# A change to a kernel

A Trainium2 kernel in Tile. Each change is traced through the code before it is run; then its result is given, and at the end why.

## The inputs

From the reference program:

~~~python
D_MODEL = 2048
BATCH = 1
SEQ = 512
DEPTH = 1
RMS_EPS = 1e-6
PLE_DIM = 256
SSD_HEAD_DIM = 64
SSD_INNER = D_MODEL
SSD_HEADS = SSD_INNER // SSD_HEAD_DIM
SSD_GROUPS = 4
SSD_STATE = 128
SSD_BC = SSD_GROUPS * SSD_STATE
SSD_CHUNK = 256
CONV_K = 4
CONV_CH = SSD_INNER + 2 * SSD_BC
POOL_WINDOWS = (2, 4, 8, 16)
POOL_WIDTH = D_MODEL
POOL_GROUPS = len(POOL_WINDOWS)
POOL_GROUP_W = POOL_WIDTH // POOL_GROUPS
ATTN_PATTERNS = ((128, 1), (512, 4), (2048, 16))
ATTN_HEAD_DIM = 128
ATTN_HEADS_PER_GROUP = 4
ATTN_HEADS = ATTN_HEADS_PER_GROUP * len(ATTN_PATTERNS)
ATTN_QKV_W = ATTN_HEADS * ATTN_HEAD_DIM
ATTN_OUT = ATTN_HEADS_PER_GROUP * ATTN_HEAD_DIM
ATTN_BLOCK = 128
N_BRANCHES = 3
IN_SIZES = (SSD_INNER, CONV_CH, SSD_HEADS,
            POOL_WIDTH, POOL_WIDTH,
            ATTN_QKV_W, ATTN_QKV_W, ATTN_QKV_W,
            ATTN_OUT,
            N_BRANCHES * D_MODEL)
N_IN = sum(IN_SIZES)
IN_SPLITS = tuple(int(s) for s in np.cumsum(IN_SIZES)[:-1])
~~~

The reference program's inputs, by name, type and shape:

~~~text
x: float32 [1, 512, 2048]
p: float32 [1, 1, 512, 256]
norm_g: float32 [1, 2048]
w_in: float32 [1, 2048, 20512]
conv_w: float32 [1, 4, 3072]
conv_b: float32 [1, 3072]
dt_bias: float32 [1, 32]
a_log: float32 [1, 32]
d_skip: float32 [1, 32]
ssd_norm_g: float32 [1, 2048]
w_br_ssd: float32 [1, 2048, 2048]
pool_w: float32 [1, 4, 512, 512]
pool_scale: float32 [1, 2048]
w_br_pool: float32 [1, 2048, 2048]
q_norm_g: float32 [1, 128]
k_norm_g: float32 [1, 128]
w_br_attn: float32 [1, 512, 2048]
w_out: float32 [1, 2048, 2048]
ple_norm_g: float32 [1, 2048]
w_ple_gate: float32 [1, 2048, 2048]
w_ple_proj: float32 [1, 256, 2048]
~~~

## The kernel

This version passes the check below.

~~~python
from collections import deque
from contextlib import ExitStack
import concourse.bass as bass
import concourse.tile as tile
from concourse import mybir
from concourse.masks import make_identity
from concourse._compat import with_exitstack
F32 = mybir.dt.float32
F32R = mybir.dt.float32r
AF = mybir.ActivationFunctionType
ALU = mybir.AluOpType
AX = mybir.AxisListType
PSUM = bass.MemoryType.PSUM
DRAM = bass.MemoryType.DRAM
L = 512
D = 2048
NT = 54
EPS = 1e-6
NEG = -3e38
SCALE = 128.0 ** -0.5
Z_SSD, XBC, BM, CM, DT = 0, 2048, 4096, 4608, 5120
U_POOL, Z_POOL, QO, KO, VO, Z_ATT, GATES = 5152, 7200, 9248, 10784, 12320, 13856, 14368
WINDOWS = (2, 4, 8, 16)
DIL = (1, 4, 4)
@with_exitstack
def hybrid_kernel(ctx: ExitStack, tc: tile.TileContext, x, p, norm_g, w_in, conv_w, conv_b, dt_bias, a_log,
                  d_skip, ssd_norm_g, w_br_ssd, pool_w, pool_scale, w_br_pool, q_norm_g, k_norm_g, w_br_attn,
                  w_out, ple_norm_g, w_ple_gate, w_ple_proj, out):
    nc = tc.nc
    V, A, G, PE = nc.vector, nc.scalar, nc.gpsimd, nc.tensor
    x, out = x[0], out[0]
    p, w_in, conv_w = p[0, 0], w_in[0], conv_w[0]
    w_br_ssd, pool_w, w_br_pool, w_br_attn = w_br_ssd[0], pool_w[0], w_br_pool[0], w_br_attn[0]
    w_out, w_ple_gate, w_ple_proj = w_out[0], w_ple_gate[0], w_ple_proj[0]
    const = ctx.enter_context(tc.tile_pool(name="const", bufs=1))
    big = ctx.enter_context(tc.tile_pool(name="big", bufs=2))
    tp = ctx.enter_context(tc.tile_pool(name="tp", bufs=NT))
    wp = ctx.enter_context(tc.tile_pool(name="wp", bufs=3))
    psum = ctx.enter_context(tc.tile_pool(name="psum", bufs=3, space=PSUM))
    dram = ctx.enter_context(tc.tile_pool(name="dram", bufs=1, space=DRAM))
    ctx.enter_context(tc.manual_schedule())
    def T(name="t", dtype=F32):
        return tp.tile([128, L], dtype, name=name, tag="t")
    def PS():
        return psum.tile([128, L], F32, name="ps", tag="s", bufs=3)
    def PG():
        return psum.tile([128, L], F32, name="pg", tag="g", bufs=5)
    def rows(t):
        return slice(t * 128, (t + 1) * 128)
    tasks, other = deque(), deque()
    now = {"t": 0}
    def step(q):
        while q:
            try:
                next(q[0])
                return
            except StopIteration:
                q.popleft()
    def tick():
        now["t"] += 1
        step(tasks)
        step(other)
    def flush():
        while tasks or other:
            tick()
    def fresh(t0, n):
        while now["t"] < t0 + n:
            yield
    plan, raws, parts = [], {}, {}
    state = {"dma": 0, "split": 0}
    EARLY = 6
    def load(n):
        while state["dma"] <= n and state["dma"] < len(plan):
            src, k, c = plan[state["dma"]]
            t = wp.tile([128, k, c], F32, name="raw", tag="raw", bufs=2)
            nc.sync.dma_start(out=t, in_=src.rearrange("(k p) c -> p k c", p=128))
            raws[state["dma"]] = t
            state["dma"] += 1
    def split(n):
        while state["split"] <= n and state["split"] < len(plan):
            i = state["split"]
            load(i)
            r = raws.pop(i)
            _, k, c = plan[i]
            if c == 32:
                hl = wp.tile([128, k, 2 * c], F32R, name="hi", tag="hi")
                A.copy(hl[:, :, 0:c], r)
                V.tensor_sub(hl[:, :, c:], r, hl[:, :, 0:c].bitcast(F32))
                parts[i] = hl
            else:
                hi = wp.tile([128, k, c], F32R, name="hi", tag="hi")
                lo = wp.tile([128, k, c], F32R, name="lo", tag="lo")
                A.copy(hi, r)
                (G if 1 < i < EARLY else V).tensor_tensor(lo, r, hi.bitcast(F32), op=ALU.subtract)
                parts[i] = (hi, lo)
            state["split"] += 1
            load(i + 2)
    jobs = []
    def product(ps, lh, ll, rh, rl, first, last):
        PE.matmul(ps, lhsT=lh, rhs=rh, start=first, stop=False)
        PE.matmul(ps, lhsT=lh, rhs=rl, start=False, stop=False)
        PE.matmul(ps, lhsT=ll, rhs=rh, start=False, stop=last)
    def job_a(w, c0, kn, xk, evac, pre=None, post=None):
        es = []
        for e in range(kn // 2):
            plan.append((w[e * 256:(e + 1) * 256, c0:c0 + L], 2, L))
            es.append(len(plan) - 1)
        def run():
            ps = {}
            for e, idx in enumerate(es):
                split(idx + (1 if idx < 4 else 2))
                hi, lo = parts.pop(idx)
                for t in range(4):
                    if e == 0:
                        ps[t] = PG()
                    for k in range(2):
                        kt = 2 * e + k
                        xh, xl = xk(kt, t)
                        product(ps[t], xh, xl, hi[:, k], lo[:, k], kt == 0, kt == kn - 1)
                if e == len(es) - 1:
                    for t in range(4):
                        evac(t, ps[t])
                    if post:
                        post()
                tick()
        jobs.append((pre, run))
    def job_b(w, c0, kn, xk, evac, pre=None, post=None, tiles=2):
        es = []
        for e in range(kn // 4):
            plan.append((w[e * 512:(e + 1) * 512, c0:c0 + tiles * 128], 4, tiles * 128))
            es.append(len(plan) - 1)
        def run():
            ps = {}
            for e, idx in enumerate(es):
                split(idx + 2)
                hi, lo = parts.pop(idx)
                for n in range(tiles):
                    if e == 0:
                        ps[n] = PG()
                    for k in range(4):
                        kt = 4 * e + k
                        xh, xl = xk(kt)
                        product(ps[n], hi[:, k, rows(n)], lo[:, k, rows(n)], xh, xl, kt == 0, kt == kn - 1)
                if e == len(es) - 1:
                    for n in range(tiles):
                        evac(n, ps[n])
                    if post:
                        post()
                tick()
        jobs.append((pre, run))
    def hook(f):
        jobs.append((f, lambda: None))
    ident = const.tile([128, 128], F32, name="ident")
    make_identity(nc, ident)
    cols = const.tile([128, 188], F32, name="cols")
    SG, PSC, PLG, CB, QK, CW, DSK = 0, 16, 32, 48, 72, 76, 172
    small = const.tile([128, 160], F32, name="small")
    small_at = {"n": 0}
    def sm(n):
        a = small_at["n"]
        small_at["n"] += n
        assert small_at["n"] <= 160
        return small[:, a:a + n]
    ss16, rt16 = sm(16), sm(16)
    ss16b, rt16b = sm(16), sm(16)
    scr16, scr16b = sm(16), sm(16)
    def rsqrt(dst, src, tmp, inv_n):
        V.tensor_scalar(src, src, inv_n, EPS, op0=ALU.mult, op1=ALU.add)
        A.activation(tmp, src, AF.Sqrt)
        V.reciprocal(dst, tmp)
        V.tensor_mul(tmp, dst, dst)
        V.tensor_mul(tmp, tmp, src)
        V.tensor_scalar(tmp, tmp, -0.5, 1.5, op0=ALU.mult, op1=ALU.add)
        V.tensor_mul(dst, dst, tmp)
    def split_to(hi, lo, src):
        A.copy(hi, src)
        V.tensor_sub(lo, src, hi.bitcast(F32))
    def split_scaled(hi, lo, ps, col):
        A.activation(hi, ps, AF.Identity, scale=col)
        V.scalar_tensor_tensor(lo, ps, col, hi.bitcast(F32), op0=ALU.mult, op1=ALU.subtract)
    def row_bcast(ap1, n, off=0):
        return bass.AP(tensor=ap1.tensor, offset=ap1.offset + off, ap=[[0, 128], [1, n]])
    ple_d = dram.tile([L, D], F32, name="ple_d")
    pT = {}
    def load_p():
        pt = []
        for i in range(2):
            t = T("p")
            nc.sync.dma_start(out=t.rearrange("q (t c) -> q t c", t=2),
                              in_=p[i * 256:(i + 1) * 256, :].rearrange("(t q) c -> q t c", q=128))
            pt.append(t)
        return pt
    xt = [[T("x") for _ in range(4)] for _ in range(4)]
    def load_xt(t):
        for j in range(4):
            nc.sync.dma_start(out=xt[t][j], in_=x[rows(t), j * L:(j + 1) * L])
    def load_columns():
        va, vb = T("va"), T("vb")
        V.memset(va[0:80, 0:128], 0.0)
        for o, ap, n in ((SG, ssd_norm_g, 16), (PSC, pool_scale, 16), (PLG, ple_norm_g, 16), (CB, conv_b, 24),
                         (QK, q_norm_g, 1), (QK + 1, k_norm_g, 1)):
            G.dma_start(out=va[o:o + n, 0:128], in_=ap[0].rearrange("(r c) -> r c", c=128))
        G.dma_start(out=vb[0:96, 0:128], in_=conv_w.rearrange("k (r c) -> (k r) c", c=128))
        for i in range(2):
            G.dma_start(out=cols[64 * i:64 * i + 64, DSK:DSK + 16],
                        in_=bass.AP(tensor=d_skip.tensor, offset=d_skip.offset + i, ap=[[0, 64], [2, 16]]))
        yield
        yield
        ps = PS()
        PE.transpose(ps[:, 0:76], va[0:76, 0:128], ident[0:76, 0:76])
        PE.transpose(ps[:, 128:224], vb[0:96, 0:128], ident[0:96, 0:96])
        V.tensor_copy(cols[:, 0:76], ps[:, 0:76])
        V.tensor_copy(cols[:, CW:CW + 96], ps[:, 128:224])
        V.tensor_mul(cols[:, QK + 2:QK + 3], cols[:, QK:QK + 1], cols[:, QK + 1:QK + 2])
    def col(o):
        return cols[:, o:o + 1]
    Hh = big.tile([128, 16, L], F32R, name="hh", tag="H")
    Hl = big.tile([128, 16, L], F32R, name="hl", tag="H")
    HT = [Hh, Hl]
    gb = []
    def warm(n):
        ps = PG()
        for _ in range(n):
            PE.matmul(ps[:, 0:128], lhsT=ident, rhs=ident, start=True, stop=True)
    def start():
        grow = T("grow")
        nc.sync.dma_start(out=grow[0:4], in_=norm_g.rearrange("o (r c) -> (o r) c", c=L))
        pt = load_p()
        load(0)
        load_xt(0)
        load(1)
        load_xt(1)
        load_xt(2)
        A.activation(scr16[:, 0:1], ident[:, 0:1], AF.Sqrt)
        def g_rows(j):
            ps = PG()
            PE.matmul(ps, lhsT=ident[0:4, j:j + 1].to_broadcast([4, 128]), rhs=grow[0:4], start=True, stop=True)
            gb.append(T("gb"))
            A.copy(gb[j], ps)
        warm(4)
        for kt in range(2):
            ps = PS()
            for t in range(4):
                c = (t % 2) * 256 + kt * 128
                PE.transpose(ps[:, rows(t)], pt[t // 2][:, c:c + 128], ident)
            pT[kt] = T("ph", F32R), T("pl", F32R)
            split_to(*pT[kt], ps)
        split(0)
        g_rows(0)
        g_rows(1)
        for j in range(2, 4):
            gb.append(T("gb"))
            G.dma_start(out=gb[j], in_=row_bcast(norm_g, L, j * L))
        load_xt(3)
    def x_sq(t):
        for j in range(4):
            sq = T("sq")
            A.activation(sq, xt[t][j], AF.Square, accum_out=ss16[:, 4 * t + j:4 * t + j + 1])
    def x_scale(t):
        V.tensor_reduce(rt16b[:, t:t + 1], ss16[:, 4 * t:4 * t + 4], axis=AX.X, op=ALU.add)
        rsqrt(rt16[:, t:t + 1], rt16b[:, t:t + 1], scr16[:, t:t + 1], 1.0 / D)
        for j in range(4):
            if j >= 2:
                G.tensor_scalar(xt[t][j], xt[t][j], rt16[:, t:t + 1], 1.0, op0=ALU.mult, op1=ALU.mult)
                G.tensor_tensor(xt[t][j], xt[t][j], gb[j], op=ALU.mult)
            else:
                V.scalar_tensor_tensor(xt[t][j], xt[t][j], rt16[:, t:t + 1], gb[j], op0=ALU.mult, op1=ALU.mult)
    def x_turn(t):
        for j in range(4):
            ps = PS()
            for k in range(4):
                PE.transpose(ps[:, rows(k)], xt[t][j][:, rows(k)], ident)
            pv = ps.rearrange("q (k c) -> q k c", k=4)
            hv, lv = Hh[:, 4 * j:4 * j + 4, rows(t)], Hl[:, 4 * j:4 * j + 4, rows(t)]
            A.copy(hv, pv)
            V.tensor_sub(lv, pv, hv.bitcast(F32))
    def x_norm():
        split(2)
        x_scale(1)
        x_sq(2)
        yield
        x_turn(0)
        split(3)
        x_scale(2)
        x_sq(3)
        yield
        x_turn(1)
        split(4)
        x_scale(3)
        yield
        x_turn(2)
        x_turn(3)
    def hk(kt):
        return HT[0][:, kt], HT[1][:, kt]
    def hkt(kt, t):
        return HT[0][:, kt, rows(t)], HT[1][:, kt, rows(t)]
    def ple_evac(j):
        def f(t, ps):
            o = T("ple")
            if t % 4:
                V.tensor_copy(o, ps)
            else:
                A.copy(o, ps)
            nc.sync.dma_start(out=ple_d[rows(t), j * L:(j + 1) * L], in_=o)
        return f
    hook(start)
    hook(lambda: (x_sq(0), split(1), x_scale(0), x_sq(1)))
    hook(lambda: tasks.append(x_norm()))
    for j in range(4):
        job_a(w_ple_proj, j * L, 2, lambda kt, t: (pT[kt][0][:, rows(t)], pT[kt][1][:, rows(t)]), ple_evac(j))
    hook(flush)
    hook(lambda: tasks.append(load_columns()))
    qT, kT, vv, oo, stat = {}, {}, {}, {}, {}
    masks = {}
    def make_masks():
        m = T("mask")
        masks["t"] = m
        G.memset(m, 0.0)
        G.affine_select(out=m[:, 0:128], in_=m[:, 0:128], compare_op=ALU.is_ge, fill=NEG, base=0,
                        pattern=[[1, 128]], channel_multiplier=-1)
        G.affine_select(out=m[:, 128:256], in_=m[:, 128:256], compare_op=ALU.is_ge, fill=NEG, base=0,
                        pattern=[[-1, 128]], channel_multiplier=1)
        G.affine_select(out=m[:, 256:384], in_=m[:, 256:384], compare_op=ALU.is_ge, fill=NEG, base=0,
                        pattern=[[-1, 128]], channel_multiplier=1)
        v = m[:, 384:388]
        V.tensor_reduce(v, ident.rearrange("q (a c) -> q c a", c=4), axis=AX.X, op=ALU.max)
        V.tensor_scalar(v, v, -NEG, NEG, op0=ALU.mult, op1=ALU.add)
        mv = m[:, 256:384].rearrange("q (a c) -> q a c", c=4)
        V.tensor_tensor(mv, mv, v[:, None, :].to_broadcast([128, 32, 4]), op=ALU.min)
    def qk_evac(raw, ss):
        def f(t, ps):
            q, sq = T("q"), T("sq")
            A.copy(q, ps)
            G.tensor_tensor(sq, q, q, op=ALU.mult)
            V.tensor_reduce(ss[:, 4 * t:4 * t + 4], sq.rearrange("q (h d) -> q h d", h=4), axis=AX.X, op=ALU.add)
            raw[t] = q
        return f
    def qk_norm(gi, raw, ss, rt, tmp, dst, is_k):
        rsqrt(rt, ss, tmp, 1.0 / 128)
        for t in range(4):
            qv = raw[t].rearrange("q (h d) -> q h d", h=4)
            V.tensor_mul(qv, qv, rt[:, 4 * t:4 * t + 4][:, :, None].to_broadcast([128, 4, 128]))
        yield
        yield
        r = DIL[gi]
        for h in range(4):
            ps = PS()
            for t in range(4):
                PE.transpose(ps[:, rows(t)], raw[t][:, rows(h)], ident)
            o = T("kT" if is_k else "qT")
            ov, iv = o, ps
            if r > 1:
                ov = o.rearrange("q (r i) -> q i r", r=r)
                iv = ps.rearrange("q (i r) -> q i r", r=r)
            if is_k:
                A.activation(ov, iv, AF.Identity, scale=col(QK + 2))
            else:
                A.copy(ov, iv)
            dst[gi, h] = o
            if h % 2 == 1:
                yield
    def attn_core(gi, t0):
        yield from fresh(t0, 2)
        nm, den = stat[gi]
        r = DIL[gi]
        for h in range(4):
            oo[gi, h] = T("o")
        for b in range(4):
            wide = gi == 0 and b > 0
            kw = 256 if wide else 128
            nh = L // kw
            k0 = (b - 1) * 128 if wide else b * 128
            if gi == 2:
                mask = masks["t"][:, 256:384]
            elif wide:
                mask = masks["t"][:, 0:256]
            else:
                mask = masks["t"][:, 128:256]
            es = []
            mx = sm_mx[:, 0:4]
            for z in range(4 // nh):
                ps = PS()
                for hh in range(nh):
                    h = z * nh + hh
                    PE.matmul(ps[:, hh * kw:(hh + 1) * kw], lhsT=qT[gi, h][:, rows(b)],
                              rhs=kT[gi, h][:, k0:k0 + kw], start=True, stop=True)
                e = T("e")
                ev = e.rearrange("q (h k) -> q h k", h=nh)
                V.tensor_add(ev, ps.rearrange("q (h k) -> q h k", h=nh),
                             mask[:, None, :].to_broadcast([128, nh, kw]))
                V.tensor_reduce(mx[:, z * nh:(z + 1) * nh], ev, axis=AX.X, op=ALU.max)
                es.append(e)
            V.tensor_scalar(nm[:, 4 * b:4 * b + 4], mx, -SCALE, None, op0=ALU.mult)
            for z in range(4 // nh):
                for hh in range(nh):
                    c = 4 * b + z * nh + hh
                    ev = es[z][:, hh * kw:(hh + 1) * kw]
                    A.activation(ev, ev, AF.Exp, bias=nm[:, c:c + 1], scale=SCALE, accum_out=den[:, c:c + 1])
            yield
            ets = []
            for z in range(4 // nh):
                ps = PS()
                for i in range(4):
                    PE.transpose(ps[:, rows(i)], es[z][:, rows(i)], ident)
                et = T("et")
                if z == 0:
                    A.copy(et, ps)
                else:
                    V.tensor_copy(et, ps)
                ets.append(et)
            yield
            ps = PS()
            for h in range(4):
                z, hh = divmod(h, nh)
                nk = kw // 128
                for kb in range(nk):
                    PE.matmul(ps[:, rows(h)], lhsT=vv[gi, k0 // 128 + kb][:, rows(h)],
                              rhs=ets[z][:, rows(hh * nk + kb)], start=kb == 0, stop=kb == nk - 1)
            for h in range(4):
                if gi == 0:
                    ov, iv = oo[gi, h][:, rows(b)], ps[:, rows(h)]
                else:
                    ov, iv = oo[gi, h].rearrange("q (i r) -> q r i", r=4)[:, b], ps[:, rows(h)]
                if h % 2:
                    V.tensor_copy(ov, iv)
                else:
                    A.copy(ov, iv)
            yield
        if gi == 2:
            other.append(combine())
    sm_mx = sm(4)
    for gi in range(3):
        stat[gi] = (sm(16), sm(16)) if gi == 0 else None
    st_more = const.tile([128, 64], F32, name="st_more")
    stat[1] = (st_more[:, 0:16], st_more[:, 16:32])
    stat[2] = (st_more[:, 32:48], st_more[:, 48:64])
    hook(make_masks)
    def v_perm(gi):
        def f(kt, t):
            if gi == 0:
                return hkt(kt, t)
            return tuple(HT[i][:, kt].rearrange("q (i r) -> q r i", r=4)[:, t] for i in range(2))
        return f
    def v_evac(gi):
        def f(t, ps):
            v = T("v")
            if t % 2:
                V.tensor_copy(v, ps)
            else:
                A.copy(v, ps)
            vv[gi, t] = v
        return f
    def attention(gi):
        rq, rk = {}, {}
        job_a(w_in, QO + gi * L, 16, hkt, qk_evac(rq, ss16),
              post=lambda: tasks.append(qk_norm(gi, rq, ss16, rt16, scr16, qT, False)))
        job_a(w_in, KO + gi * L, 16, hkt, qk_evac(rk, ss16b),
              post=lambda: tasks.append(qk_norm(gi, rk, ss16b, rt16b, scr16b, kT, True)))
        job_a(w_in, VO + gi * L, 16, v_perm(gi), v_evac(gi), post=lambda: tasks.append(attn_core(gi, now["t"])))
    for gi in range(3):
        attention(gi)
    zs_att, Ya = {}, {}
    def za_evac(j):
        def f(n, ps):
            z = T("za")
            A.activation(z, ps, AF.Silu)
            zs_att[2 * j + n] = z
        return f
    w_d = dram.tile([12, L], F32, name="w_d")
    def combine():
        rw = {}
        for gi in range(3):
            r = DIL[gi]
            for s in range(2):
                ps = PS()
                for b in range(4):
                    PE.transpose(ps[0:4, rows(b)], stat[gi][s][:, 4 * b:4 * b + 4], ident)
                o = T("st")
                ov, iv = o[0:4], ps[0:4]
                if r > 1:
                    ov = ov.rearrange("q (i r) -> q r i", r=r)
                    iv = iv.rearrange("q (r i) -> q r i", r=r)
                A.copy(ov, iv)
                rw[gi, s] = o
            yield
        m = T("mn")
        V.tensor_tensor(m[0:4], rw[0, 0][0:4], rw[1, 0][0:4], op=ALU.min)
        V.tensor_tensor(m[0:4], m[0:4], rw[2, 0][0:4], op=ALU.min)
        for gi in range(3):
            V.tensor_sub(rw[gi, 0][0:4], m[0:4], rw[gi, 0][0:4])
            A.activation(rw[gi, 0][0:4], rw[gi, 0][0:4], AF.Exp)
            G.tensor_tensor(rw[gi, 1][0:4], rw[gi, 0][0:4], rw[gi, 1][0:4], op=ALU.mult)
        yield
        z = rw[0, 1]
        V.tensor_add(z[0:4], z[0:4], rw[1, 1][0:4])
        V.tensor_add(z[0:4], z[0:4], rw[2, 1][0:4])
        for i in range(4):
            V.reciprocal(z[0:4, rows(i)], z[0:4, rows(i)])
            yield
        for gi in range(3):
            V.tensor_mul(rw[gi, 0][0:4], rw[gi, 0][0:4], z[0:4])
            G.dma_start(out=w_d[4 * gi:4 * gi + 4, :], in_=rw[gi, 0][0:4])
        yield
        yield
        for h in range(4):
            for gi in range(3):
                wb = T("wb")
                nc.sync.dma_start(out=wb, in_=row_bcast(w_d, L, (4 * gi + h) * L))
                rw[gi, h, "b"] = wb
            yield
            for gi in range(3):
                (V if gi == 0 else G).tensor_tensor(oo[gi, h], oo[gi, h], rw[gi, h, "b"], op=ALU.mult)
            yield
            o = oo[0, h]
            V.tensor_add(o, o, oo[1, h])
            V.tensor_add(o, o, oo[2, h])
            V.tensor_mul(o, o, zs_att[h])
            Ya[h] = o
    for j in range(2):
        job_b(w_in, Z_ATT + j * 256, 16, hk, za_evac(j))
    conv = {}
    def conv_evac(ct0):
        def f(n, ps):
            ct = ct0 + n
            a = T("cv")
            A.activation(a, ps, AF.Identity, bias=col(CB + ct), scale=col(CW + 72 + ct))
            for s in range(1, 4):
                V.scalar_tensor_tensor(a[:, s:], ps[:, :L - s], col(CW + (3 - s) * 24 + ct), a[:, s:],
                                       op0=ALU.mult, op1=ALU.add)
            A.activation(a, a, AF.Silu)
            conv[ct] = a
        return f
    dts = {}
    acT_d = dram.tile([128, 128], F32, name="acT_d")
    eaT_d = dram.tile([128, 128], F32, name="eaT_d")
    def dt_prep():
        d0 = T("dt0")
        dts["bias"], dts["a"] = d0[:, 0:32], d0[:, 32:64]
        dts["d0"] = d0
        for o, ap in ((0, dt_bias), (32, a_log)):
            nc.sync.dma_start(out=d0[:, o:o + 32], in_=row_bcast(ap, 32))
        A.activation(dts["a"], dts["a"], AF.Exp)
        c = T("tri")
        dts["c"] = c
        G.memset(c, 1.0)
        G.affine_select(out=c[:, 0:128], in_=c[:, 0:128], compare_op=ALU.is_ge, fill=0.0, base=0,
                        pattern=[[1, 128]], channel_multiplier=-1)
        dts["tri"], dts["one"] = c[:, 0:128], c[:, 128:256]
    hook(dt_prep)
    def dt_evac(ps):
        o = T("dtf")
        A.copy(o[0:64], ps[0:64])
        other.append(dt_task(o))
    def dt_task(o):
        d1, d2 = T("dt1"), T("dt2")
        d0 = dts["d0"]
        dt, da, acum, ea = (d1[:, rows(i)] for i in range(4))
        dec, etot, t1, t2 = (d2[:, rows(i)] for i in range(4))
        t3, t4 = d0[:, rows(1)], d0[:, rows(2)]
        dts.update(dt=dt, acum=acum, ea=ea, dec=dec, etot=etot)
        yield
        yield
        ps = PS()
        for c in range(4):
            PE.transpose(ps[:, c * 64:c * 64 + 64], o[0:64, rows(c)], ident[0:64, 0:64])
        cv = lambda a: a.rearrange("q (c h) -> q c h", c=4)
        bc = lambda a: a[:, None, :].to_broadcast([128, 4, 32])
        pv = ps[:, 0:256].rearrange("q (c s h) -> q c s h", c=4, s=2)
        V.tensor_tensor(cv(t1), pv[:, :, 0], bc(dts["bias"]), op=ALU.add)
        V.tensor_tensor(cv(t1), pv[:, :, 1], cv(t1), op=ALU.add)
        V.scalar_tensor_tensor(t2, t1, -1.0, t1, op0=ALU.mult, op1=ALU.max)
        A.activation(t2, t2, AF.Exp, scale=-1.0)
        yield
        V.tensor_scalar(t3, t2, 2.0, None, op0=ALU.add)
        V.reciprocal(t4, t3)
        V.tensor_mul(t2, t2, t4)
        V.tensor_mul(t3, t2, t2)
        yield
        V.tensor_scalar(t4, t3, 1.0 / 17, None, op0=ALU.mult)
        for k in (15, 13, 11, 9, 7, 5, 3):
            V.scalar_tensor_tensor(t4, t4, 1.0 / k, t3, op0=ALU.add, op1=ALU.mult)
        yield
        V.scalar_tensor_tensor(t4, t4, 1.0, t2, op0=ALU.add, op1=ALU.mult)
        V.tensor_scalar(t1, t1, 0.0, None, op0=ALU.max)
        V.scalar_tensor_tensor(dt, t4, 2.0, t1, op0=ALU.mult, op1=ALU.add)
        V.scalar_tensor_tensor(cv(da), cv(dt), -1.0, bc(dts["a"]), op0=ALU.mult, op1=ALU.mult)
        yield
        yield
        ps = PS()
        PE.matmul(ps[:, 0:128], lhsT=dts["tri"], rhs=da, start=True, stop=True)
        PE.matmul(ps[:, 128:256], lhsT=dts["one"], rhs=da, start=True, stop=True)
        V.tensor_copy(acum, ps[:, 0:128])
        A.activation(ea, ps[:, 0:128], AF.Exp)
        A.activation(etot, ps[:, 128:256], AF.Exp)
        V.tensor_sub(dec, ps[:, 128:256], acum)
        A.activation(dec, dec, AF.Exp)
        yield
        yield
        ps = PS()
        PE.transpose(ps[:, 0:128], acum, ident)
        PE.transpose(ps[:, 128:256], ea, ident)
        V.tensor_copy(t1, ps[:, 0:128])
        V.tensor_copy(t2, ps[:, 128:256])
        G.dma_start(out=acT_d[:, :], in_=t1)
        G.dma_start(out=eaT_d[:, :], in_=t2)
    btok, cbm = {}, {}
    def ssd_prep(t0):
        yield from fresh(t0, 2)
        for j in range(4):
            bt, ct = conv[16 + j], conv[20 + j]
            ps = PS()
            for c in range(4):
                PE.transpose(ps[:, rows(c)], bt[:, rows(c)], ident)
            btok[j] = T("btok")
            A.copy(btok[j], ps)
            ps = PS()
            for c in range(4):
                PE.matmul(ps[:, rows(c)], lhsT=bt[:, rows(c)], rhs=ct[:, rows(c)], start=True, stop=True)
            cbm[j] = T("cbm")
            V.tensor_mul(cbm[j].rearrange("q (c l) -> q c l", c=4), ps.rearrange("q (c l) -> q c l", c=4),
                         dts["tri"][:, None, :].to_broadcast([128, 4, 128]))
            yield
    bcs, bc_at = {}, {"n": 0}
    def load_bc(n):
        while bc_at["n"] <= min(n, 15):
            j, c = divmod(bc_at["n"], 4)
            b = [T("bc"), T("bc")]
            r = c * 32 + 8 * j
            for i in range(2):
                nc.sync.dma_start(out=b[i], in_=row_bcast(acT_d, L, (r + 4 * i) * 128))
            if c > 0:
                e = T("eb")
                for i in range(2):
                    nc.sync.dma_start(out=e[64 * i:64 * i + 64].rearrange("q (r l) -> q r l", r=4),
                                      in_=bass.AP(tensor=eaT_d.tensor, offset=eaT_d.offset + (r + i) * 128,
                                                  ap=[[0, 64], [256, 4], [1, 128]]))
                b.append(e)
            bcs[bc_at["n"]] = b
            bc_at["n"] += 1
    def ssd_core(j, t0):
        S = None
        hv = lambda a: a.rearrange("q (h d) -> q h d", h=8)
        def hb(name, c):
            return dts[name][:, c * 32 + 8 * j:c * 32 + 8 * j + 8][:, :, None].to_broadcast([128, 8, 64])
        st = {}
        def front(c):
            load_bc(4 * j + c + 2)
            bc = bcs.pop(4 * j + c)
            ps = PS()
            for k in range(4):
                PE.transpose(ps[:, rows(k)], conv[4 * j + k][:, rows(c)], ident)
            xtok, xdt, xdec = T("xtok"), T("xdt"), None
            A.copy(xtok, ps)
            G.tensor_tensor(hv(xdt), hv(xtok), hb("dt", c), op=ALU.mult)
            if c < 3:
                xdec = T("xdec")
                G.tensor_tensor(hv(xdec), hv(xdt), hb("dec", c), op=ALU.mult)
            for i in range(2):
                for h in range(4):
                    n = c * 32 + 8 * j + 4 * i + h
                    V.tensor_scalar(bc[i][:, rows(h)], bc[i][:, rows(h)], dts["acum"][:, n:n + 1], 0.0,
                                    op0=ALU.subtract, op1=ALU.min)
                A.activation(bc[i], bc[i], AF.Exp)
            st[c] = (bc, xdt, xdec)
        load_bc(4 * j)
        yield from fresh(t0, 2)
        front(0)
        yield
        for c in range(4):
            if c < 3:
                front(c + 1)
                yield
            bc, xdt, xdec = st.pop(c)
            for i in range(2):
                bv = bc[i].rearrange("q (h l) -> q h l", h=4)
                V.tensor_mul(bv, bv, cbm[j][:, rows(c)][:, None, :].to_broadcast([128, 4, 128]))
            if c > 0:
                po = PS()
                for k in range(4):
                    PE.matmul(po[:, rows(k)], lhsT=S[:, rows(k)], rhs=conv[20 + j][:, rows(c)],
                              start=True, stop=True)
                y = bc[2]
                V.tensor_mul(y, po, y)
            if c < 3:
                pst = PS()
                PE.matmul(pst, lhsT=btok[j][:, rows(c)], rhs=xdec, start=True, stop=True)
                if c == 0:
                    S = T("S")
                    V.tensor_copy(S, pst)
                else:
                    V.tensor_mul(hv(S), hv(S), hb("etot", c))
                    V.tensor_add(S, S, pst)
            yield
            pd = PS()
            for h in range(8):
                q = slice(64 * (h % 2), 64 * (h % 2) + 64)
                PE.matmul(pd[q, rows(h // 2)], lhsT=xdt[:, h * 64:h * 64 + 64], rhs=bc[h // 4][:, rows(h % 4)],
                          start=True, stop=True)
            if c > 0:
                V.tensor_add(y, y, pd)
            else:
                y = pd
            for k in range(4):
                o = conv[4 * j + k][:, rows(c)]
                V.scalar_tensor_tensor(o, o, col(DSK + 4 * j + k), y[:, rows(k)], op0=ALU.mult, op1=ALU.add)
            ssd_done[j] = c
            yield
    ssd_done = {}
    dt_job_entry = len(plan)
    plan.append((w_in[:, DT:DT + 32], 16, 32))
    def dt_run():
        split(dt_job_entry + 2)
        hl = parts.pop(dt_job_entry)
        ps = PG()
        for kt in range(16):
            xh, xl = hk(kt)
            PE.matmul(ps[0:64], lhsT=hl[:, kt], rhs=xh, start=kt == 0, stop=False)
            PE.matmul(ps[0:64], lhsT=hl[:, kt], rhs=xl, start=False, stop=kt == 15)
        dt_evac(ps)
        tick()
    jobs.append((None, dt_run))
    for ct in range(16, 24, 2):
        job_b(w_in, XBC + ct * 128, 16, hk, conv_evac(ct),
              post=(lambda: tasks.append(ssd_prep(now["t"]))) if ct == 22 else None)
    for j in range(4):
        for i in range(2):
            ct = 4 * j + 2 * i
            job_b(w_in, XBC + ct * 128, 16, hk, conv_evac(ct),
                  post=(lambda j=j: tasks.append(ssd_core(j, now["t"]))) if i else None)
    Y, Yh, Yl, sq_sum = conv, {}, {}, {}
    def z_evac(kt0):
        def f(n, ps):
            kt = kt0 + n
            assert ssd_done[kt // 4] == 3
            z = T("zs")
            A.activation(z, ps, AF.Silu)
            y = Y[kt]
            V.tensor_mul(y, y, z)
            A.activation(z, y, AF.Square)
            if kt == 0:
                sq_sum["t"] = z
            else:
                G.tensor_tensor(sq_sum["t"], sq_sum["t"], z, op=ALU.add)
        return f
    for kt in range(0, 16, 2):
        job_b(w_in, Z_SSD + kt * 128, 16, hk, z_evac(kt))
    def y_norm():
        yield
        s, r, v = sq_sum["t"], T("r"), T("v")
        ps = PS()
        PE.matmul(ps, lhsT=dts["one"], rhs=s, start=True, stop=True)
        V.tensor_scalar(v, ps, 1.0 / D, EPS, op0=ALU.mult, op1=ALU.add)
        A.activation(s, v, AF.Sqrt)
        for i in range(4):
            V.reciprocal(r[:, rows(i)], s[:, rows(i)])
        V.tensor_mul(s, r, r)
        V.tensor_mul(s, s, v)
        V.tensor_scalar(s, s, -0.5, 1.5, op0=ALU.mult, op1=ALU.add)
        V.tensor_mul(r, r, s)
        yield
        for k0 in range(0, 16, 3):
            ks = range(k0, min(k0 + 3, 16))
            for kt in ks:
                V.scalar_tensor_tensor(Y[kt], Y[kt], col(SG + kt), r, op0=ALU.mult, op1=ALU.mult)
            for kt in ks:
                Yh[kt], Yl[kt] = T("yh", F32R), T("yl", F32R)
                A.copy(Yh[kt], Y[kt])
                (V if kt % 3 == 0 else G).tensor_tensor(Yl[kt], Y[kt], Yh[kt].bitcast(F32), op=ALU.subtract)
            yield
    hook(lambda: tasks.append(y_norm()))
    m, gs, done = {}, {}, {i: 0 for i in range(16)}
    def gate_job(br, f):
        def ev(n, ps):
            g = T("g")
            A.activation(g, ps, AF.Sigmoid)
            gs[2 * f + n] = g
        job_b(w_in, GATES + br * D + f * 256, 16, hk, ev)
    def br_job(w, kn, xk, f, first, pre=None):
        def ev(n, ps):
            i = 2 * f + n
            done[i] += 1
            g = gs.pop(i)
            V.tensor_mul(g, g, ps)
            if first:
                m[i] = g
            else:
                G.tensor_tensor(m[i], m[i], g, op=ALU.add)
        job_b(w, f * 256, kn, xk, ev, pre=pre)
    def merge(br, w, kn, xk, first, pre=None, after_gates=None):
        gate_job(br, 0)
        for f in range(8):
            if f < 7:
                gate_job(br, f + 1)
            if f == 6 and after_gates:
                hook(after_gates)
            br_job(w, kn, xk, f, first, pre=pre if f == 0 else None)
    merge(0, w_br_ssd, 16, lambda kt: (Yh[kt], Yl[kt]), True, pre=flush)
    Yah = {}
    def ya_split():
        for h in range(4):
            a, b = T("yah", F32R), T("yal", F32R)
            split_to(a, b, Ya[h])
            Yah[h] = (a, b)
            yield
    hook(lambda: tasks.append(ya_split()))
    merge(2, w_br_attn, 4, lambda kt: Yah[kt], False, pre=flush)
    inv = const.tile([128, 16], F32, name="inv")
    def make_inv():
        for t in range(16):
            G.memset(inv[:, t:t + 1], 1.0 / (t + 1))
    hook(make_inv)
    Yp, Yph = {}, {}
    def pool_group(g):
        w = WINDOWS[g]
        u, zp, pl = {}, {}, {}
        def u_evac(i):
            def f(n, ps):
                u[2 * i + n] = T("u")
                A.copy(u[2 * i + n], ps)
            return f
        def pooled():
            for k in range(4):
                s = u[k]
                d = 1
                while d < w:
                    s2 = T("s")
                    V.tensor_copy(s2[:, 0:d], s[:, 0:d])
                    V.tensor_add(s2[:, d:], s[:, d:], s[:, :L - d])
                    s = s2
                    d *= 2
                q = T("q")
                V.scalar_tensor_tensor(q, s, 1.0 / w, u[k], op0=ALU.mult, op1=ALU.subtract)
                V.tensor_mul(s[:, 0:w - 1], s[:, 0:w - 1], inv[:, 0:w - 1])
                V.tensor_sub(q[:, 0:w - 1], s[:, 0:w - 1], u[k][:, 0:w - 1])
                a, b = T("plh", F32R), T("pll", F32R)
                split_to(a, b, q)
                pl[k] = (a, b)
                yield
        def zp_evac(i):
            def f(n, ps):
                zp[2 * i + n] = T("zp")
                A.activation(zp[2 * i + n], ps, AF.Silu)
            return f
        def lin_evac(i):
            def f(n, ps):
                k = 2 * i + n
                kt = 4 * g + k
                V.scalar_tensor_tensor(zp[k], ps, col(PSC + kt), zp[k], op0=ALU.mult, op1=ALU.mult)
                Yp[kt] = zp[k]
            return f
        for i in range(2):
            job_b(w_in, U_POOL + g * L + i * 256, 16, hk, u_evac(i),
                  post=(lambda: tasks.append(pooled())) if i else None)
        for i in range(2):
            job_b(w_in, Z_POOL + g * L + i * 256, 16, hk, zp_evac(i))
        for i in range(2):
            job_b(pool_w[g], i * 256, 4, lambda kt: pl[kt], lin_evac(i), pre=flush)
    for g in range(4):
        pool_group(g)
    def yp_split():
        for kt in range(16):
            a, b = T("yph", F32R), T("ypl", F32R)
            split_to(a, b, Yp[kt])
            Yph[kt] = (a, b)
            if kt % 2:
                yield
    hook(lambda: tasks.append(yp_split()))
    MT = {}
    def m_split():
        for i in range(16):
            assert done[i] == 3
            split_to(MT["h"][:, i], MT["l"][:, i], m[i])
            if i % 2:
                yield
    def after_gates():
        MT["h"] = big.tile([128, 16, L], F32R, name="mh", tag="H")
        MT["l"] = big.tile([128, 16, L], F32R, name="ml", tag="H")
        tasks.append(m_split())
    merge(1, w_br_pool, 16, lambda kt: Yph[kt], False, pre=flush, after_gates=after_gates)
    hook(flush)
    xn, Xh, Xl = {}, {}, {}
    def load_x(j):
        for t in range(4):
            xn[t, j] = T("xn")
            nc.sync.dma_start(out=xn[t, j], in_=x[rows(t), j * L:(j + 1) * L])
    def wo_evac(j):
        def f(t, ps):
            V.tensor_add(xn[t, j], xn[t, j], ps)
            sq = T("sq")
            A.activation(sq, xn[t, j], AF.Square, accum_out=ss16[:, 4 * t + j:4 * t + j + 1])
        return f
    def xn_task(j):
        yield
        for k in range(4):
            kt = 4 * j + k
            ps = PS()
            for t in range(4):
                PE.transpose(ps[:, rows(t)], xn[t, j][:, rows(k)], ident)
            Xh[kt], Xl[kt] = T("xh", F32R), T("xl", F32R)
            split_scaled(Xh[kt], Xl[kt], ps, col(PLG + kt))
            if k == 1:
                yield
        if j == 3:
            V.tensor_reduce(rt16b[:, 0:4], ss16.rearrange("q (t j) -> q t j", t=4), axis=AX.X, op=ALU.add)
            rsqrt(rt16[:, 0:4], rt16b[:, 0:4], scr16[:, 0:4], 1.0 / D)
    for j in range(4):
        job_a(w_out, j * L, 16, lambda kt, t: (MT["h"][:, kt, rows(t)], MT["l"][:, kt, rows(t)]), wo_evac(j),
              pre=lambda j=j: load_x(j), post=lambda j=j: tasks.append(xn_task(j)))
    ple = {}
    def load_ple(j):
        for t in range(4):
            ple[t] = T("ple")
            nc.sync.dma_start(out=ple[t], in_=ple_d[rows(t), j * L:(j + 1) * L])
    def gate_evac(j):
        def f(t, ps):
            s = T("sg")
            n = 2 if j == 3 and t == 3 else 1
            w = L // n
            for i in range(n):
                c = slice(i * w, (i + 1) * w)
                A.activation(s[:, c], ps[:, c], AF.Sigmoid, scale=rt16[:, t:t + 1])
                V.tensor_mul(s[:, c], s[:, c], ple[t][:, c])
                V.tensor_add(xn[t, j][:, c], xn[t, j][:, c], s[:, c])
                eng = nc.sync if j == 3 else G
                eng.dma_start(out=out[rows(t), j * L + i * w:j * L + (i + 1) * w], in_=xn[t, j][:, c])
        return f
    for j in range(4):
        job_a(w_ple_gate, j * L, 16, lambda kt, t: (Xh[kt][:, rows(t)], Xl[kt][:, rows(t)]), gate_evac(j),
              pre=(lambda j=j: load_ple(j)))
    for pre, run in jobs:
        if pre:
            pre()
        run()
    flush()
_INS = ['x', 'p', 'norm_g', 'w_in', 'conv_w', 'conv_b', 'dt_bias', 'a_log', 'd_skip', 'ssd_norm_g', 'w_br_ssd',
        'pool_w', 'pool_scale', 'w_br_pool', 'q_norm_g', 'k_norm_g', 'w_br_attn', 'w_out', 'ple_norm_g',
        'w_ple_gate', 'w_ple_proj']
_OUTS = [((1, 512, 2048), 'float32')]
def kernel(**inputs):
    import numpy as _np
    import concourse.bacc as _bacc
    import concourse.tile as _tile
    from concourse import mybir as _mybir
    from concourse.bass_utils import run_bass_kernel_spmd as _run
    nc = _bacc.Bacc("TRN2", target_bir_lowering=False, num_devices=1)
    arrays, args = {}, []
    for name in _INS:
        a = _np.ascontiguousarray(inputs[name])
        arrays[f"in_{name}_dram"] = a
        args.append(nc.dram_tensor(f"in_{name}_dram", a.shape, _mybir.dt.from_np(a.dtype), kind="ExternalInput").ap())
    for i, (shape, dtype) in enumerate(_OUTS):
        dt = _mybir.dt.from_np(_np.dtype(dtype))
        args.append(nc.dram_tensor(f"out_{i}_dram", shape, dt, kind="ExternalOutput").ap())
    with _tile.TileContext(nc) as tc:
        hybrid_kernel(tc, *args)
    r = _run(nc, [arrays], core_ids=[0])
    got = tuple(r.results[0][f"out_{i}_dram"] for i in range(len(_OUTS)))
    return got[0]
~~~

## The check

Each version is built for the chip and then run in the instruction-level simulator with its race detector on. The run must end, and the outputs must be finite and agree with the reference within bounds. A version can fail by a data race, a semaphore race, a deadlock, NaN or inf, wrong values, a read of memory that it has not written, or a refusal by the build. The simulator fills memory that was never written with NaN and refuses most reads of bytes that still belong to an earlier tile. Tile gives a tile its slot at its first write; tiles of one tag take their slots in the order in which the code first writes them, while other ready work may be reordered; a deadlock over slots is found when the kernel is built. The race detector takes semaphore waits and drains, with what follows from them, as order. Queue order serves between TensorE's matmuls and transposes, except in the row-tile case below; on another engine it does not order a compute instruction's write after an earlier compute instruction's read, whatever the distance. It also counts as data races, when nothing orders them, two engines on one PSUM bank and 32-partition quadrant, reads included; two matmuls from different row tiles of one tiling mode into one bank and quadrant; and two Pool instructions in which different Q7 cores both read or both write the same 16 partitions, the cores being counted from each operand's start partition. A wait on an engine's compute instruction covers its earlier compute instructions. Most reads of SBUF or PSUM bytes last written under another tensor's name are refused, padding included.

## Change 1, to the kernel above

~~~diff
--- before.py
+++ after.py
@@ -14,7 +14,7 @@
 DRAM = bass.MemoryType.DRAM
 L = 512
 D = 2048
-NT = 54
+NT = 52
 EPS = 1e-6
 NEG = -3e38
 SCALE = 128.0 ** -0.5
@@ -72,7 +72,7 @@
     def load(n):
         while state["dma"] <= n and state["dma"] < len(plan):
             src, k, c = plan[state["dma"]]
-            t = wp.tile([128, k, c], F32, name="raw", tag="raw", bufs=2)
+            t = wp.tile([128, k, c], F32, name="raw", tag="raw", bufs=3)
             nc.sync.dma_start(out=t, in_=src.rearrange("(k p) c -> p k c", p=128))
             raws[state["dma"]] = t
             state["dma"] += 1
@@ -94,7 +94,7 @@
                 (G if 1 < i < EARLY else V).tensor_tensor(lo, r, hi.bitcast(F32), op=ALU.subtract)
                 parts[i] = (hi, lo)
             state["split"] += 1
-            load(i + 2)
+            load(i + 3)
     jobs = []
     def product(ps, lh, ll, rh, rl, first, last):
         PE.matmul(ps, lhsT=lh, rhs=rh, start=first, stop=False)
@@ -913,14 +913,13 @@
             nc.sync.dma_start(out=ple[t], in_=ple_d[rows(t), j * L:(j + 1) * L])
     def gate_evac(j):
         def f(t, ps):
-            s = T("sg")
             n = 2 if j == 3 and t == 3 else 1
             w = L // n
             for i in range(n):
                 c = slice(i * w, (i + 1) * w)
-                A.activation(s[:, c], ps[:, c], AF.Sigmoid, scale=rt16[:, t:t + 1])
-                V.tensor_mul(s[:, c], s[:, c], ple[t][:, c])
-                V.tensor_add(xn[t, j][:, c], xn[t, j][:, c], s[:, c])
+                A.activation(ps[:, c], ps[:, c], AF.Sigmoid, scale=rt16[:, t:t + 1])
+                V.tensor_mul(ple[t][:, c], ps[:, c], ple[t][:, c])
+                V.tensor_add(xn[t, j][:, c], xn[t, j][:, c], ple[t][:, c])
                 eng = nc.sync if j == 3 else G
                 eng.dma_start(out=out[rows(t), j * L + i * w:j * L + (i + 1) * w], in_=xn[t, j][:, c])
         return f
~~~

### Trace

1. Hunks in diff order.
- Hunk 1: `NT` 54 to 52; tag "t" of pool `tp` loses two [128, 512] fp32 slots.
- Hunk 2: tag "raw" of `wp` goes from 2 to 3 slots.
- Hunk 3: `load(i + 2)` becomes `load(i + 3)`; the weight DMAs on `nc.sync` run one plan entry further ahead.
- Hunk 4: `gate_evac` drops the "sg" tile. The Sigmoid writes the PSUM tile `ps` (tag "g") in place, the product lands in `ple[t]`, and the add reads `ple[t]`.

2. SBUF space. A "t" slot is 512 × 4 = 2048 bytes per partition, so two fewer slots free 4096 bytes. A raw slot is sized to the largest entry: job_a [2, 512] is 4096 bytes, job_b [4, 256] is 4096, the dt entry [16, 32] is 2048. One more slot adds 4096. The net change is 0. Before: tp 110592, big 65536, raw 8192, hi 12288, lo 12288, const 512 + 752 + 640 + 256 + 64 = 2224, total 211120. After: tp 106496, raw 12288, total again 211120, against about 212992 usable. Any padding is the same on both sides, so space closes.

3. Raw slots. Does the deeper prefetch need more than three? `start` issues `load(0)`, `load(1)`, then `split(0)` pops raw 0, writes its readers `A.copy(hi, r)` and the subtract, and calls `load(3)`, which loads 2 and 3. Raw 3 is the fourth tile and takes raw 0's slot, whose readers are already written. In general raw i+3 is written after both readers of raw i. In `x_norm`, `split(2)` loads 5 on raw 2's slot, `split(4)` loads 7 on raw 4's. At the end `state["dma"] < len(plan)` stops the loads. Could the sync queue now block earlier? The DMA for raw i+3 waits on split i, the same relation that raw i+2 had to split i with two slots, at the same place in the code. The readers precede it, so no cycle forms.

4. "t" slots: the peak number of live tiles should not exceed 52, since the code runs under `tc.manual_schedule()` and a first write needing a slot whose last reader is written later deadlocks if that reader depends on the write or stands behind it on its engine. Each phase is counted, one tick per plan entry.

5. Final phase. `job_a(w_out, ...)` leaves 16 xn tiles; `xn_task` makes 32 Xh/Xl tiles. `load_ple(0)` adds 4. That is 16 + 32 + 4 = 52. Before the change "sg" made 53. Are others live? `m[i]` were last read in `m_split`, flushed by `hook(flush)`; "sq" tiles have no later reader; masks, tri, dt tiles finished long before. `xn_task(3)` is appended in the post of the last w_out job, whose tick consumes the first `yield`; `load_ple(0)` then writes 4 tiles at 16 + 24 + 4 = 44; ticks after gate entries 0 and 1 bring Xh/Xl 12 to 15, reaching 52 exactly. Those tiles are read at entries 6 and 7 (kt 12 to 15), and `rt16` is set on the same tick, before the evacuation. `load_ple(1)` needs 4 slots: `ple[t]` and `xn[t, 0]` of job 0 have all readers written earlier. It fits with nothing to spare.

6. Pool merge. m is 16 tiles, Yp 16. `yp_split` converts two per tick: before the last pair 16 + 2 + 28 = 46, plus gates. Two gate jobs give 8 ticks and 4 "g" tiles; gate 1's evacuation comes before tick 8, so 46 + 4 + 2 = 52 while kt 14 is split, then Yp[14] frees, 51 + 2 = 53 for kt 15. This needs a recount. Before the pair (14, 15): m 16, Yp 2, Yph 28, g 4 = 50. `split_to` of kt 14 adds 2, giving 52; Yp[14] is released after its subtract, giving 51; kt 15 adds "yph" (52) and "ypl" (53) while Yp[15] is still read by the subtract that writes "ypl". Whether 53 is reached depends on the tick count.

7. Ticks for `yp_split`. It yields after each odd kt, so tick n splits kt 2n−2 and 2n−1. `merge` runs `gate_job(1, 0)`: 4 entries, ticks 1 to 4, evacuation before tick 4, 2 g tiles. Then `gate_job(1, 1)`: entries with ticks 5, 6, 7; on `e == len(es) - 1` the evacuation writes 2 more g tiles, then `tick()` 8 splits kt 14 and 15. Was the queue empty at the hook? The last `job_b(pool_w[g], ..., pre=flush)` empties it and appends nothing, so tick 1 goes to `yp_split`. The count of step 6 stands at tick 8.

8. Are all 53 really live when "ypl" 15 is first written? m[0..15]: read later by `G.tensor_tensor(m[i], m[i], g, ...)` in the br jobs. gs[0..3]: read in `br_job` 0 and 1 evacuations, which need matmuls over all `Yph[kt]`, kt 15 included. Yph 0 to 14: 30 tiles, read by all eight br jobs. Yph[15] hi: 1. Yp[15]: 1, read by `V.tensor_sub(lo, src, hi.bitcast(F32))`, the very instruction that first writes "ypl". Sum: 16 + 4 + 30 + 1 + 1 = 52, and "ypl" is the 53rd. With `NT = 54` this fits; with 52 no slot is free. Could any holder be released without "ypl" 15? gs[0], gs[1] need `ps` of br job 0, whose last `product` reads `xl` of kt 15. Each Yph tile is read by br job 7, whose PSUM tiles and weights come after br job 0 in their tags, and m waits on those evacuations and `m_split`. Could gate 1's g tiles be delayed instead? Tiles of one tag are first written in code order, so they come first. The subtract waits for ever.

9. An earlier peak? In `y_norm`, Y 16 becomes Yh/Yl in groups of three, with Ya 4, r and up to 4 g: the last split holds 30 + 1 + 2 + 4 + 4 plus few others, about 42. In the SSD merge Yh/Yl 32 + Ya 4 + m grows to 14 with g in flight: at br job 7, m[0..13] and gs 14, 15 give 32 + 4 + 16 = 52; at f = 6, 12 m + 4 g gives 52 as well. That fits exactly. Any further excess could be the same kind of failure.

10. Hunk 4 legality. ScalarE reads and writes fp32 PSUM, which the Trainium skill page "PSUM — Partial Sum Buffer" allows; `V.tensor_mul` takes one PSUM input. In the split case (j = 3, t = 3) the second Sigmoid writes the bank VectorE read in the first half; Tile serializes two engines on one bank within a tensor. The next user of the bank begins with `start=first`. `ple[t]` is written by its DMA before the read.

11. Weighing. Space, raw slots and the PSUM rewrite close. The final phase was trimmed to 52, but the split of Yp[15] needs 53 "t" slots on every schedule. The forecast is a slot deadlock, found when the kernel is built.

Verdict before the run: it deadlocks (chance of passing: 6 in 100).

### Result

The version deadlocked.

~~~text
DeadlockException: Deadlock detected!
Tile raw_13828 (needed by I-13829, InstDMACopy from kernel.py::76) is waiting for a slot of tag 'raw' (without tag= or offset=, a tile's tag is its name) of pool 'wp' (bufs=3); all of that tag's slots are held by raw_13710, raw_13748, raw_13786.
Tile ypl_13821 (needed by I-13823, InstTensorTensor from kernel.py::177) is waiting for a slot of tag 't' of pool 'tp' (bufs=52); all of that tag's slots are held by g_13654, g_13656, g_13812, g_13814, g_7701, g_7703, g_7887, g_7889, g_8142, g_8144, g_8392, g_8394, g_8642, g_8644, g_8892, g_8894, g_9142, g_9144, g_9392, g_9394, yph_13540, yph_13544, yph_13578, yph_13582, yph_13616, yph_13620, yph_13658, yph_13662, yph_13698, yph_13702, yph_13736, yph_13740, yph_13774, yph_13778, yph_13816, yph_13820, ypl_13541, ypl_13545, ypl_13579, ypl_13583, ypl_13617, ypl_13621, ypl_13659, ypl_13663, ypl_13 [cut]
If the tiles on a line above must be live at the same time, raise bufs= for their tag or give some of them another tag.
  line 953, in kernel: with _tile.TileContext(nc) as tc:
~~~

## Trying a fix

Step 8 found this: `ypl_13821` is its 53rd tile, and `bufs=52` the new `NT`. The printed holders include 20 g and 16 yph; the list is cut. The raw line is likely a consequence. The last split must precede gate 1's evacuation.

~~~diff
--- before.py
+++ after.py
@@ -863,5 +863,5 @@
             split_to(a, b, Yp[kt])
             Yph[kt] = (a, b)
-            if kt % 2:
+            if kt % 3 == 2:
                 yield
     hook(lambda: tasks.append(yp_split()))
~~~

Three splits per tick put kt 15 at tick 6, after gate 0's evacuation and before gate 1's at tick 8. Its peak is 16 m, 2 g, 30 earlier halves, Yp[15] and two new halves: 51. Gate 1 then gives 16 + 32 + 4 = 52, and later gates follow a branch evacuation that frees two. Space is unchanged. The final phase also needs exactly 52, so an uncounted tile there is the remaining risk. Chance of passing: 88 in 100.

The patched version passed the check.

The run confirms that splitting kt 15 before gate 1's evacuation removes the deadlock; the patched version was not run on a chip. The patch cures the fault and gives up no part of the change, only the spread of the splits over 8 ticks. The cause's "must precede" is too strong: a split of kt 15 needing one slot fewer would also do. No hunk was tested alone.

## Why change 1 failed

A first write needs a free slot of its tag. A holder whose last read is that very write, or depends on it, cannot free one. The rule comes from the message and from the code of `split_to` and the branch jobs, which need `Yph[15]`. `NT = 54` protected these lines before the change.

On a chip. The build stops while the instructions are being ordered, so no program exists and nothing reaches a chip.

The trace in hindsight. Steps 6 to 8 decided it: the tick count put gate 1's evacuation before the split of kt 14 and 15. Step 4 is false in "Each phase is counted": the attention, `ssd_core` and `pool_group` phases were given no count. The patched version, which keeps `NT = 52`, three raw slots and the in-place Sigmoid, settles for the check those phases, the exact fits of 52 in steps 5 and 9, and steps 2, 3 and 10.

To carry over. When `bufs` of a shared tag is lowered, count the live tiles at each first write in every phase, following the ticks of interleaved generators. Include both the source and the outputs of a split, since the source is held until the last output is written.
